# A change to a kernel

A Trainium2 kernel in Tile for eight cores. Each change is traced through the code before it is run; then its result is given, and at the end why.

## The inputs

From the reference program:

~~~python
D_MODEL = 1024
BATCH = 1
SEQ = 512
DEPTH = 2
GRID_W = 64
CTX_LEN = 256
RET_HEADS = 4
RET_DIM = 64
RET_W = RET_HEADS * RET_DIM
RET_CHUNK = 128
MLA_HEADS = 8
MLA_NOPE = 64
MLA_ROPE = 32
MLA_V = 64
MLA_Q_RANK = 256
MLA_KV_RANK = 128
MLA_W = MLA_HEADS * MLA_V
POOL_GROUPS = 4
POOL_WINDOWS = (2, 4, 8, 16)
POOL_W = D_MODEL - RET_W - MLA_W
POOL_GDIM = POOL_W // POOL_GROUPS
MIX_W = RET_W + MLA_W + POOL_W
IN_SIZES = (RET_W, RET_W, RET_W, RET_W, MLA_Q_RANK, MLA_KV_RANK, MLA_ROPE, POOL_W)
IN_W = sum(IN_SIZES)
D_FF = 4 * D_MODEL
Q_BLOCK = 128
ROPE_BASE = 10000.0
EPS = 1e-6
kernel_name = "hybrid_retention_mla_pool_dit"
_drawn_inputs = setup_float32
def setup_float32(seed: int = 0) -> dict:
    key = jax.random.key(0)
    ks = jax.random.split(key, 20)
    f32 = jnp.float32
    def nrm(k, shape, fan_in):
        return jax.random.normal(k, shape, f32) * (fan_in ** -0.5)
    def gain(k, shape):
        return 1.0 + 0.02 * jax.random.normal(k, shape, f32)
    base = 1.0 - 2.0 ** (-5.0 - jnp.arange(RET_HEADS, dtype=f32))
    logit = jnp.log(base) - jnp.log1p(-base)
    ret_decay_logit = jnp.broadcast_to(logit, (DEPTH, 2, RET_HEADS)) + 0.1 * jax.random.normal(ks[12], (DEPTH, 2, RET_HEADS), f32)
    return {
        "x": jax.random.normal(ks[0], (BATCH, SEQ, D_MODEL), f32),
        "c": jax.random.normal(ks[1], (BATCH, D_MODEL), f32),
        "ctx": jax.random.normal(ks[2], (BATCH, CTX_LEN, D_MODEL), f32),
        "c_ctx": jax.random.normal(ks[3], (D_MODEL,), f32),
        "w_ada": nrm(ks[4], (DEPTH, D_MODEL, 6 * D_MODEL), D_MODEL),
        "b_ada": 0.01 * jax.random.normal(ks[5], (DEPTH, 6 * D_MODEL), f32),
        "norm_mix": gain(ks[6], (DEPTH, D_MODEL)),
        "w_in": nrm(ks[7], (DEPTH, D_MODEL, IN_W), D_MODEL),
        "q_norm": gain(ks[8], (DEPTH, MLA_Q_RANK)),
        "w_uq": nrm(ks[9], (DEPTH, MLA_Q_RANK, MLA_HEADS * (MLA_NOPE + MLA_ROPE)), MLA_Q_RANK),
        "kv_norm": gain(ks[10], (DEPTH, MLA_KV_RANK)),
        "w_ukv": nrm(ks[11], (DEPTH, MLA_KV_RANK, MLA_HEADS * (MLA_NOPE + MLA_V)), MLA_KV_RANK),
        "ret_decay_logit": ret_decay_logit,
        "w_pool": nrm(ks[13], (DEPTH, POOL_GROUPS, POOL_GDIM, POOL_GDIM), POOL_GDIM),
        "pool_scale": 1.0 + 0.1 * jax.random.normal(ks[14], (DEPTH, POOL_W), f32),
        "w_out": nrm(ks[15], (DEPTH, MIX_W, D_MODEL), MIX_W),
        "norm_mlp": gain(ks[16], (DEPTH, D_MODEL)),
        "w_ff1": nrm(ks[17], (DEPTH, D_MODEL, D_FF), D_MODEL),
        "w_ff2": nrm(ks[18], (DEPTH, D_FF, D_MODEL), D_FF),
        "norm_final": gain(ks[19], (D_MODEL,)),
    }
def setup_float32(seed=0):
    import zlib
    import numpy as np
    out = dict(_drawn_inputs(seed))
    spreads = {}
    factors = {'norm_mix': 4.255, 'q_norm': 8.0, 'kv_norm': 8.0, 'norm_mlp': 2.839, 'norm_final': 2.899}
    for name, (base, spread) in spreads.items():
        noise = np.random.default_rng([zlib.crc32(name.encode()), seed]).standard_normal(out[name].shape)
        drawn = base * np.exp(spread * noise) if base else spread * noise
        out[name] = __import__('jax').numpy.asarray(drawn.astype(out[name].dtype))
    for name, factor in factors.items():
        out[name] = (out[name] * factor).astype(out[name].dtype)
    return out
def setup_inputs():
    return {k: jnp.asarray(v).astype(jnp.bfloat16) for k, v in setup_float32(0).items()}
~~~

## The kernel

This version passes the check below. Parts that the changes do not touch are left out, as marked.

~~~python
from contextlib import ExitStack
import numpy as np
import concourse.bass as bass
from concourse import mybir
from concourse.masks import make_identity
BF = mybir.dt.bfloat16
F32 = mybir.dt.float32
H16 = mybir.dt.float16
A = mybir.AluOpType
AF = mybir.ActivationFunctionType
X = mybir.AxisListType.X
EPS = 1e-6
def input_shard_spec():
    ax = ("core_a", "core_b", "hbm")
    return {
        "x": (None, ax, None),
        "ctx": (None, ax, None),
        "c": (None, ax),
        "c_ctx": (ax,),
        "w_ada": (None, ax, None),
        "w_ff1": (None, None, ax),
        "w_ff2": (None, ax, None),
    }
def _f16(a):
    return np.ascontiguousarray(a).astype(np.float16)
def _angles(dim):
    n = dim // 4
    inv = 10000.0 ** (-np.arange(n, dtype=np.float64) / n)
    t = np.arange(512)
    row, col = t // 64, t % 64
    return np.concatenate([row[:, None] * inv, col[:, None] * inv], axis=-1)
# ... lines 32 to 64 left out
def kernel(tc, ins, outs):
# ... lines 66 to 82 left out
    V, S, T, G, SP = nc.vector, nc.scalar, nc.tensor, nc.gpsimd, nc.sync
    sync_dep = mybir.DependencyInfo(mybir.DependencyClass.Sync, mybir.DependencyReason.DATA)
    pid = nc.partition_id()
    hf = pid // 4
    hd = pid % 4
    def after(i, *deps):
        for d in deps:
            tc.add_manual_dep(i.ins, d.ins.name, sync_dep, reason="pace")
        return i
    WARM = {3: 3}
    nps = [0]
    hot = [0]
    def heat(n):
        hot[0] = n
    def fill(t):
        n, hot[0] = hot[0], 0
        for _ in range(WARM.get(nps[0], 0) + n):
            T.matmul(t[:, 0:512], lhsT=wz[:, 0:128], rhs=wz[:], start=True, stop=True)
        nps[0] += 1
        return t
    def pA():
        return fill(psa.tile([128, 1024], F32, name=f"pA{nps[0]}_", tag="A"))
    def pB():
        return fill(psb.tile([128, 512], F32, name=f"pB{nps[0]}_", tag="B"))
    def st(shape, dt, name, l=""):
        return sb.tile(shape, dt, name=f"{name}{l}", tag=name)
    es.enter_context(tc.manual_schedule())
    rows1 = sb.tile([128, 128], BF, name="rows1")
    rows2 = sb.tile([14, 128], BF, name="rows2")
    crow = sb.tile([2, 128], BF, name="crow")
    ada = sb.tile([128, 6144], BF, name="ada")
    xt = sb.tile([96, 1024], BF, name="xt")
    wAg = sb.tile([128, 8, 256], BF, name="wAg")
    wAc = sb.tile([128, 8, 416], BF, name="wAc")
    wB = sb.tile([128, 8, 256], BF, name="wB")
    wuq = sb.tile([128, 2, 128], BF, name="wuq")
    wukv = sb.tile([128, 128], BF, name="wukv")
    wout = sb.tile([128, 8, 1024], BF, name="wout")
    w1 = sb.tile([128, 8, 512], BF, name="w1")
    w2 = sb.tile([128, 4, 1024], BF, name="w2")
    tabqk = sb.tile([128, 1024], H16, name="tabqk")
    tabq = sb.tile([128, 512], H16, name="tabq")
    tabk = sb.tile([128, 64], H16, name="tabk")
    perm = sb.tile([128, 128], H16, name="perm")
    band = sb.tile([128, 1280], H16, name="band")
    hbase = sb.tile([128, 2], F32, name="hbase")
    dec = sb.tile([1, 16], BF, name="dec")
    pscale = sb.tile([128, 2], BF, name="pscale")
    wpool = sb.tile([64, 2, 64], BF, name="wpool")
    def win(l):
        return ins["w_in"][l].rearrange("(k p) n -> p k n", p=128)
    def load_wac(l, k0, k1):
        return SP.dma_start(out=wAc[:, k0:k1], in_=win(l)[:, k0:k1, 1024:1440])
    def load_wag(l):
        return SP.dma_start(out=wAg[:], in_=win(l)[:, :, 768:1024])
    def load_wb(l, c, src):
        return SP.dma_start(out=wB[:, :, c:c + 64], in_=win(l)[:, :, bass.ds(hd * 64 + src, 64)])
    def load_small(l):
        src = ins["w_uq"][l].rearrange("(k p) n -> p k n", p=128)
        a = SP.dma_start(out=wuq[:, :, 0:96], in_=src[:, :, bass.ds(pid * 96, 96)])
        b = SP.dma_start(out=wukv[:], in_=ins["w_ukv"][l, :, bass.ds(pid * 128, 128)])
        return a, b
    def load_wout(l, i):
        src = ins["w_out"][l]
        if i < 2:
            return SP.dma_start(out=wout[0:64, 4 * i:4 * i + 4, :], in_=src[256 + 256 * i:512 + 256 * i, :].rearrange("(r p) n -> p r n", p=64))
        off = hf * 768 if i == 2 else 768 - hf * 768
        return SP.dma_start(out=wout[64:128, 4 * i - 8:4 * i - 4, :], in_=src[bass.ds(off, 256), :].rearrange("(r p) n -> p r n", p=64))
    def load_w1(l, k0, k1):
        return SP.dma_start(out=w1[:, k0:k1, :], in_=ins["w_ff1"][l].rearrange("(k p) n -> p k n", p=128)[:, k0:k1, :])
    def load_w2(l, k0, k1):
        return SP.dma_start(out=w2[:, k0:k1, :], in_=ins["w_ff2"][l].rearrange("(k p) n -> p k n", p=128)[:, k0:k1, :])
    def load_ada(l, j0, j1):
        return SP.dma_start(out=ada[:, j0 * 1024:j1 * 1024], in_=ins["w_ada"][l, :, j0 * 1024:j1 * 1024])
# ... lines 157 to 162 left out
    SP.dma_start(out=xt[64:96, :], in_=ins["ctx"][0])
    SP.dma_start(out=hbase[:], in_=d_base[bass.ds(pid, 1)].rearrange("o p n -> (o p) n"))
    SP.dma_start(out=rows1[0:96, :], in_=ins["b_ada"][:, :].rearrange("l (r p) -> (l r) p", p=128))
    SP.dma_start(out=rows1[96:112, :], in_=ins["norm_mix"][:, :].rearrange("l (r p) -> (l r) p", p=128))
    SP.dma_start(out=rows1[112:128, :], in_=ins["norm_mlp"][:, :].rearrange("l (r p) -> (l r) p", p=128))
    ident = sb.tile([128, 128], BF, name="ident")
    make_identity(nc, ident[:])
    eps = sb.tile([128, 1], F32, name="eps")
    V.memset(eps[:], EPS)
    wz = sb.tile([128, 512], BF, name="wz")
    V.memset(wz[:], 0.0)
    ones = {}
    for n in (1024, 256, 128, 64):
        ones[n] = sb.tile([128, 128], BF, name=f"ones{n}")
        V.memset(ones[n][:], 1.0 / n)
    one_row = sb.tile([1, 128], BF, name="one_row")
    V.memset(one_row[:], 1.0)
    mxz = sb.tile([128, 6, 97], H16, name="mxz")
    vv = sb.tile([128, 6, 128], H16, name="vv")
    mxa = sb.tile([128, 2, 4], F32, name="mxa")
    hL = sb.tile([128, 8, 512], H16, name="hL")
    hC = sb.tile([128, 8, 256], H16, name="hC")
    cL = sb.tile([128, 3, 512], H16, name="cL")
    cC = sb.tile([128, 3, 256], H16, name="cC")
    kf = sb.tile([128, 768], H16, name="kf")
    mixr = [sb.tile([128, 8, t], H16, name=f"mixr{t}") for t in (96, 64)]
    rcb = sb.tile([128, 8, 32], H16, name="rcb")
    rbc = [(mixr[1][:], rcb[:]), (mixr[0][:, :, 0:64], None)]
    LATP = ((0, 3), (3, 6), (6, 8))
    CTXP = ((0, 4), (4, 8))
    ffrL = [sb.tile([128, 8, (b - a) * 64], H16, name=f"ffrL{a}") for a, b in LATP]
    ffrC = [sb.tile([128, 8, (b - a) * 32], H16, name=f"ffrC{a}") for a, b in CTXP]
    modg = [sb.tile([128, 8, n], F32, name=f"modg{i}") for i, n in enumerate((32, 64, 96))]
    ofin = [wout[:, j, :].rearrange("p (b c) -> p b c", b=8) for j in range(4)]
    rcol = sb.tile([128, 1], F32, name="rcol")
    shared = [rcb[:], rcol[:], hL[:], hC[:], cL[:], cC[:], kf[64:96], wout[:]] + [t[:] for t in mixr + ffrL + ffrC + modg]
    io = sb.tile([128, 1280], H16, name="io")
    G.iota(io[:, 0:1024].rearrange("p (a b) -> p a b", a=4), [[-128, 4], [1, 256]], base=0, channel_multiplier=-1, allow_small_or_imprecise_dtypes=True)
    G.iota(io[:, 1024:1280].rearrange("p (a b) -> p a b", a=2), [[-128, 2], [1, 128]], base=0, channel_multiplier=-1, allow_small_or_imprecise_dtypes=True)
    iof = sb.tile([128, 512], H16, name="iof")
    G.iota(iof[:].rearrange("p (a b) -> p a b", a=2), [[-128, 2], [1, 256]], base=256, channel_multiplier=-1, allow_small_or_imprecise_dtypes=True)
    iob = sb.tile([128, 512], H16, name="iob")
# ... lines 205 to 210 left out
    def send(dst, src, repeat=None, rearrange=None, sync=None, sizes=None):
        s = sems.pop(0)
        inc = cc.remote_dma_broadcast_einops(dst, src, remote_sem=s, repeat=repeat, rearrange=rearrange, sizes=sizes)
        trig = cc.last_trigger
        cc.wait_inc(s, inc, acquire=[dst if sync is None else sync])
        return trig
    def send_tok(dst, src):
        n = dst.shape[2]
        return send(dst.rearrange("p k (r t) -> p k r t", r=8), src, repeat="R p k t -> S p k R t", sync=dst)
    pt = psb.tile([128, 144], BF, name="ptr", tag="B")
    T.transpose(pt[:, 142:144], crow[:], ident[0:2, 0:2])
    cT = sb.tile([128, 144], F32, name="cT")
    V.tensor_copy(cT[:, 142:144], pt[:, 142:144])
    cT2 = sb.tile([128, 14], F32, name="cT2")
    nfin = cT2[:, 0:8]
    sc = sb.tile([128, 2], F32, name="sc")
# ... lines 227 to 229 left out
    scb = sb.tile([128, 2], H16, name="scb")
    V.tensor_tensor(scb[:], sc[:], cT[:, 142:144], A.mult)
    modf = [sb.tile([128, 6, 8, 2], F32, name=f"modf{l}") for l in range(2)]
    ms_inst = []
    def mods_mm(j0, j1, act=False, dst=None):
        p = pB()
        n = (j1 - j0) * 16
        for m in range(j0 * 8, j1 * 8):
            o = (m - j0 * 8) * 2
            T.matmul(p[:, o:o + 2], lhsT=ada[:, m * 128:(m + 1) * 128], rhs=scb[:], start=True, stop=True)
        ms = st([128, n], F32, f"ms{n}") if dst is None else dst
        o = 0 if dst is None else j0 * 16
        ms_inst.append((S.copy if act else V.tensor_copy)(ms[:, o:o + n], p[:, 0:n]))
        return ms
    def mods_ag(dst, ms):
        return send(dst[:], ms[:], repeat="R p f -> S p R f")
    def mods_send(j0, j1, dst, act=False):
        return mods_ag(dst, mods_mm(j0, j1, act))
    def mods_recv(l, j0, j1, dst):
        mods_sum(l, j0, j1, dst)
        mods_bias(l, j0, j1)
    def mods_sum(l, j0, j1, dst):
        mv = modf[l][:, j0:j1].rearrange("p j k g -> p (j k g)")
        V.tensor_reduce(mv, dst[:].rearrange("p r c -> p c r"), axis=X, op=A.add)
    def mods_bias(l, j0, j1):
        n = (j1 - j0) * 16
        m3 = modf[l][:, j0:j1].rearrange("p j k g -> p (j k) g")
        bb = cT[:, 48 * l + j0 * 8:48 * l + j1 * 8].unsqueeze(2).to_broadcast([128, n // 2, 2])
        V.tensor_tensor(m3, m3, bb, A.add)
    def make_gain(l, j, c0, name):
        g = sb.tile([128, 8, 2], F32, name=name)
        nb = cT[:, c0:c0 + 8].unsqueeze(2).to_broadcast([128, 8, 2])
        V.scalar_tensor_tensor(g[:], modf[l][:, j], 1.0, nb, A.add, A.mult)
        return g
    TT = (64, 32)
    C0 = (0, 64)
    x = [sb.tile([128, 8, n], F32, name=f"x{n}") for n in TT]
    xg = [sb.tile([128, 8, n], F32, name=f"xg{n}") for n in TT]
    sq = [sb.tile([128, 8, n], BF, name=f"sq{n}") for n in TT]
    h = [sb.tile([128, 8, n], H16, name=f"h{n}") for n in TT]
    def build_lg():
        pd = pB()
        T.matmul(pd[:, 0:16], lhsT=one_row[:], rhs=dec[:], start=True, stop=True)
        V.tensor_copy(dsel[:].unsqueeze(2), pd[:, 0:16].rearrange("p (a h) -> p a h", h=4)[:, :, bass.ds(hd, 1)])
        S.activation(dab[:], dsel[:], AF.Abs)
        S.activation(dab[:], dab[:], AF.Exp, scale=-1.0)
        S.activation(dab[:], dab[:], AF.Ln, bias=1.0)
    def build_lg2():
        V.tensor_scalar(nlg[:], lg[:], -1.0, None, A.mult)
        V.tensor_scalar(lgb[:], lg[:], hbase[:, 0:1], None, A.mult)
        lgb1 = lgb[:].rearrange("p (l d) -> p l d", d=2)[:, :, 1]
        V.tensor_scalar(lgb1, lgb1, -1.0, None, A.mult)
    dsel = sb.tile([128, 4], F32, name="dsel")
    dab = sb.tile([128, 4], F32, name="dab")
    lg = sb.tile([128, 4], F32, name="lg")
    nlg = sb.tile([128, 4], F32, name="nlg")
    lgb = sb.tile([128, 4], F32, name="lgb")
    dpos = sb.tile([128, 1280], H16, name="dpos")
    def build_pos(op, dst):
        for lo, hi, c in ((0, 1024, 0), (1024, 1280, 1)):
            V.tensor_scalar(dst[:, lo:hi], io[:, lo:hi], hbase[:, c:c + 1], 0.0, A.add, op)
    D = [sb.tile([128, 1792], H16, name="D")] * 2
    E1 = sb.tile([128, 1280], H16, name="E1")
    E2 = sb.tile([128, 1280], H16, name="E2")
    E3 = sb.tile([128, 1024], H16, name="E3")
    def decay_exp_a(l):
        n = 1280 if l == 0 else 1024
        S.activation(E1[:, 0:n], dpos[:, 0:n], AF.Exp, scale=lg[:, 2 * l:2 * l + 1])
        S.activation(E2[:, 0:n], io[:, 0:n], AF.Exp, scale=nlg[:, 2 * l + 1:2 * l + 2])
    def decay_exp_b(l, part=0):
        if part == 0:
            S.activation(E3[:, 0:512], iof[:], AF.Exp, scale=lg[:, 2 * l:2 * l + 1], bias=lgb[:, 2 * l:2 * l + 1])
        else:
            S.activation(E3[:, 512:1024], iob[:], AF.Exp, scale=lg[:, 2 * l + 1:2 * l + 2], bias=lgb[:, 2 * l + 1:2 * l + 2])
    def decay_mul(l):
        e = G
        e.tensor_tensor(D[l][:, 0:1024], E1[:, 0:1024], E2[:, 0:1024], A.mult)
        if l == 0:
            e.tensor_tensor(D[l][:, 1536:1792], E1[:, 1024:1280], E2[:, 1024:1280], A.mult)
    def decay_add(l):
        G.tensor_tensor(D[l][:, 1024:1536], E3[:, 0:512], E3[:, 512:1024], A.add)
    mods_send(0, 2, modg[0])
    after(load_wac(0, 0, 4), ms_inst[0])
    load_wac(0, 4, 8)
    SP.dma_start(out=rows2[0:8, :], in_=ins["norm_final"][:].rearrange("(r p) -> r p", p=128))
# ... lines 315 to 317 left out
    load_wb(0, 64, 256)
    SP.dma_start(out=tabk[64:128, :], in_=d_kpe[bass.ds(pid, 1)].rearrange("o p n -> (o p) n"))
    px = psa.tile([128, 8, 64], BF, name="px", tag="A")
    px2 = psa.tile([128, 8, 32], BF, name="px2", tag="A")
# ... lines 322 to 326 left out
    def rstd0(g):
        c = slice(C0[g], C0[g] + TT[g])
        for k in range(8):
            T.matmul(pn[:, c], lhsT=ones[1024][:], rhs=sq[g][:, k, :], start=k == 0, stop=k == 7)
        S.activation(r0[g][:], pn[:, c], AF.Ln, bias=eps[:])
        S.activation(r0[g][:], r0[g][:], AF.Exp, scale=-0.5)
    def norm0(g):
        V.tensor_tensor(xg[g][:], x[g][:], r0[g][:].unsqueeze(1).to_broadcast([128, 8, TT[g]]), A.mult)
# ... lines 335 to 343 left out
    V.scalar_tensor_tensor(lg[:], dsel[:], 0.0, dab[:], A.min, A.subtract)
    mods_sum(0, 0, 2, modg[0])
    norm0(0)
    mods_bias(0, 0, 2)
    rstd0(1)
    def norm_sq(g, k0, k1, gain, eng=None):
        S.activation(sq[g][:, k0:k1], x[g][:, k0:k1], AF.Square)
        (eng or V).tensor_tensor(xg[g][:, k0:k1], x[g][:, k0:k1], gain[:, k0:k1, g:g + 1].to_broadcast([128, k1 - k0, TT[g]]), A.mult)
    def norm_sum(pn, g, k0, k1, off=None):
        o = C0[g] if off is None else off
        for k in range(k0, k1):
            T.matmul(pn[:, o:o + TT[g]], lhsT=ones[1024][:], rhs=sq[g][:, k, :], start=k == 0, stop=k == 7)
    def norm_rstd(pn, g, off=None):
        o = C0[g] if off is None else off
        r = st([128, TT[g]], F32, f"rn{g}")
        S.activation(r[:], pn[:, o:o + TT[g]], AF.Ln, bias=eps[:])
        S.activation(r[:], r[:], AF.Exp, scale=-0.5)
        return r
    def norm_apply(r, g, k0, k1, shift, out=True):
        shp = [128, k1 - k0, TT[g]]
        V.tensor_tensor(xg[g][:, k0:k1], xg[g][:, k0:k1], r[:].unsqueeze(1).to_broadcast(shp), A.mult)
        V.tensor_tensor(h[g][:, k0:k1], xg[g][:, k0:k1], shift[:, k0:k1, g:g + 1].to_broadcast(shp), A.add)
        dst = (hL, hC)[g]
        return send_tok(dst[:, k0:k1], h[g][:, k0:k1]) if out else None
    silug = sb.tile([128, 4, 96], H16, name="silug")
    def prep_weights(l):
        wk2 = st([128, 8, 64], BF, "wk2", l)
        V.tensor_copy(wk2[:, :, 0:32], wAc[:, :, 384:416])
        V.tensor_copy(wk2[:, :, 32:48], wAc[:, :, 400:416])
        V.tensor_copy(wk2[:, :, 48:64], wAc[:, :, 384:400])
        return wk2
    def prep_uq():
        V.tensor_copy(wuq[:, :, 96:112], wuq[:, :, 80:96])
        V.tensor_copy(wuq[:, :, 112:128], wuq[:, :, 64:80])
    def prep_vm0():
        wvm = sb.tile([128, 8], F32, name="wvm_0")
        wvt = sb.tile([128, 64], F32, name="wva", tag="xt")
        for k in range(4, 8):
            S.activation(wvt[:], wB[:, k, 128:192], AF.Copy, scale=1.0 / 64.0, accum_out=wvm[:, k:k + 1])
        buf = sb.tile([128, 4, 64], F32, name="wvt", tag="fsC4")
# ... lines 384 to 390 left out
    def prep_vm(l):
        wvm = st([128, 8], F32, "wvm", l)
        V.tensor_reduce(wvm[:], wB[:, :, 128:192], axis=X, op=A.add)
        V.tensor_scalar(wvm[:], wvm[:], 1.0 / 64.0, None, A.mult)
        return wvm
    def prep_v(l, wvm, eng):
        wvu = st([128, 8, 64], H16, "wvu", l)
        eng.tensor_tensor(wvu[:], wB[:, :, 128:192], wvm[:].unsqueeze(2).to_broadcast([128, 8, 64]), A.subtract)
        return wvu
    kt_inst = []
    wd = psa.tile([128, 1024], F32, name="wd", tag="A")
    def dum(n):
        for _ in range(n):
            T.matmul(wd[:, 0:512], lhsT=wz[:, 0:128], rhs=wz[:], start=True, stop=True)
# ... lines 405 to 410 left out
        def pk_mm(k0, k1):
            for k in range(k0, k1):
                T.matmul(pk[0:64, 0:n], lhsT=wk2[:, k, :], rhs=h[g][:, k, :], start=k == 0, stop=k == 7)
# ... lines 414 to 430 left out
    def own_stage(l, g, wk2):
        return own_red(l, g, own_mm(l, g, wk2))
# ... lines 433 to 460 left out
    def gate_stage(l):
        gate_act(l, gate_mm(l))
    def gate_mm(l):
        pg = pB()
        for i in range(2):
            for g in range(2 - l):
                for k in range(8):
                    T.matmul(pg[:, i * 128 + C0[g]:i * 128 + C0[g] + TT[g]], lhsT=wAg[:, k, i * 128:i * 128 + 128], rhs=h[g][:, k, :], start=k == 0, stop=k == 7)
        return pg
    def gate_act(l, pg):
        Tq = 96 if l == 0 else 64
        pgv = pg[:, 0:256].rearrange("p (i t) -> p i t", t=128)[:, :, 0:Tq]
        sg_ = st([128, 2, 96], F32, "sg", l)
        sg = sg_[:, :, 0:Tq]
        S.activation(sg, pgv, AF.Exp, scale=-1.0)
        S.activation(sg, sg, AF.Ln, bias=1.0)
        S.activation(sg, sg, AF.Exp, scale=-1.0)
        sv = silug[64:128, :, 0:Tq].rearrange("p (i e) t -> p e i t", e=2)
        for e in range(2):
            V.tensor_tensor(sv[:, e], pgv[e * 64:e * 64 + 64], sg[e * 64:e * 64 + 64], A.mult)
# ... lines 481 to 483 left out
    def qk_mm(M, k0, k1):
        if k0 == 0:
            M.qk = pB()
        for k in range(k0, k1):
            T.matmul(M.qk[:], lhsT=wB[:, k, 0:128], rhs=hL[:, k, :], start=k == 0, stop=k == 7)
    def qk_evac(M):
        l = M.l
        M.qks = st([128, 512], H16, "qks", l)
        S.copy(M.qks[:], M.qk[:])
        M.qh = st([64, 384], H16, "qh", l)
        M.kh = st([64, 768], H16, "kh", l)
    def qk_lat(M):
        qk_mm(M, 0, 8)
        qk_evac(M)
    def rope_a(M, eng=V):
        M.rt1 = st([128, 512], H16, "rt1", M.l)
        eng.tensor_tensor(M.rt1[:], M.qks[:], tabqk[:, 0:512], A.mult)
    def qk_rope(M):
        qk_perm(M)
        qk_rot(M)
    def qk_perm(M):
        M.pp = pp = pB()
        T.matmul(pp[:], lhsT=perm[:], rhs=M.qks[:], start=True, stop=True)
    def qk_rot(M):
        rt2 = st([128, 512], H16, "rt2", M.l)
        V.tensor_tensor(rt2[:], M.pp[:], tabqk[:, 512:1024], A.mult)
        M.rt2 = rt2
    def rope_b(M):
        rt1, rt2 = M.rt1, M.rt2
        V.tensor_tensor(M.qh[:, 0:256], rt1[0:64, bass.ds(hf * 256, 256)], rt2[0:64, bass.ds(hf * 256, 256)], A.add)
        V.tensor_tensor(M.kh[:, 0:512], rt1[64:128, :], rt2[64:128, :], A.add)
    def qk_ctx(M):
        qk = pB()
        for k in range(8):
            T.matmul(qk[:, 0:256], lhsT=wB[:, k, 0:128], rhs=hC[:, k, :], start=k == 0, stop=k == 7)
        S.copy(M.kh[:, 512:768], qk[64:128, 0:256])
        if M.l == 0:
            S.mul(M.qh[:, 256:384], qk[0:64, bass.ds(hf * 128, 128)], 0.125)
    def v_proj(M, t0, t1):
        vu = pB()
        for e, t in ((e, t) for e in range(2) for t in range(t0, t1)):
            for k in range(8):
                lt = hL[:, k, t * 128:t * 128 + 128] if t < 4 else hC[:, k, t * 128 - 512:t * 128 - 384]
                c = (t - t0) * 128 + (64 if e == 0 else 0)
                T.matmul(vu[:, c:c + 64], lhsT=lt, rhs=wB[:, k, 192:256] if e == 0 else M.wvu[:, k, :], start=k == 0, stop=k == 7)
        S.copy(M.vus[:, t0:t1], vu[:, 0:(t1 - t0) * 128].rearrange("p (a b) -> p a b", b=128))
    def mla_lat(M, mid=None):
# ... lines 531 to 539 left out
        for t in range(4):
            T.matmul(pv[:, t * 64:t * 64 + 64], lhsT=cL[:, 2, t * 128:t * 128 + 128], rhs=wukv[:, 64:128], start=True, stop=True)
        M.qf = st([128, 768], H16, "qf", l)
        qt = st([128, 512], H16, "qt", l)
        S.mul(M.qf[:, 0:512], qa[:], qscale)
        V.tensor_tensor(qt[64:128, :], M.qf[64:128, 0:512], tabq[64:128, :], A.mult)
        V.tensor_tensor(M.qf[64:96, 0:512], qt[64:96, :], qt[96:128, :], A.add)
        S.copy(kf[0:64, 0:512], kn[0:64, :])
        S.copy(vv[:, 0:4, 0:64], pv[:, 0:256].rearrange("p (a b) -> p a b", b=64))
    def mla_ctx(M):
        kn = pB()
        T.matmul(kn[0:64, 0:256], lhsT=wukv[:, 0:64], rhs=cC[:, 2, :], start=True, stop=True)
        S.copy(kf[0:64, 512:768], kn[0:64, 0:256])
        if M.l == 0:
            qa = pB()
            for m in range(2):
                T.matmul(qa[:, 0:256], lhsT=wuq[:, m, :], rhs=cC[:, m, :], start=m == 0, stop=m == 1)
            S.mul(M.qf[0:96, 512:768], qa[0:96, 0:256], qscale)
        pv = pB()
        for t in range(2):
            T.matmul(pv[:, t * 64:t * 64 + 64], lhsT=cC[:, 2, t * 128:t * 128 + 128], rhs=wukv[:, 64:128], start=True, stop=True)
        S.copy(vv[:, 4:6, 0:64], pv[:, 0:128].rearrange("p (a b) -> p a b", b=64))
    def mixview(t, l, lo, hi):
        Tq = 96 if l == 0 else 64
        return t[lo:hi, 0:4 * Tq].rearrange("p (r t) -> p r t", t=Tq)
    def pool_stage(M):
        l = M.l
        n = 384 if l == 0 else 256
        pp = pB()
        pv = mixview(pp, l, 0, 64)
        for t in range(4):
            T.matmul(pv[:, :, 0:64], lhsT=M.vus[:, t, 64:128], rhs=band[:, t * 256:t * 256 + 256].rearrange("p (r t) -> p r t", t=64), start=t == 0, stop=t == 3)
        if l == 0:
            for t in range(2):
                T.matmul(pv[:, :, 64:96], lhsT=M.vus[:, 4 + t, 64:128], rhs=band[:, 1024 + t * 128:1152 + t * 128].rearrange("p (r t) -> p r t", t=32), start=t == 0, stop=t == 1)
        pls = st([64, 384], H16, "pls", l)
        V.tensor_copy(pls[:, 0:n], pp[0:64, 0:n])
        if l == 0:
            V.tensor_copy(pscf[64:128, :], pscale[64:128, :])
        M.pls = pls
    def pool_out(M):
        l = M.l
        n = 384 if l == 0 else 256
        py = pB()
        T.matmul(py[64:128, 0:n], lhsT=wpool[:, l, :], rhs=M.pls[:, 0:n], start=True, stop=True)
        V.tensor_scalar(M.mix[64:128, bass.ds(4 - hf * 4, 4), :], mixview(py, l, 64, 128), pscf[64:128, l:l + 1], None, A.mult)
    def scores(M, t):
        s = pA()
        lq = M.qf[0:96, t * 128:t * 128 + 128]
        if t < 4:
            T.matmul(s[:, 0:512], lhsT=lq, rhs=kf[0:96, 0:512], start=True, stop=True)
            T.matmul(s[:, 512:768], lhsT=lq, rhs=kf[0:96, 512:768], start=True, stop=True)
        else:
            T.matmul(s[:, 0:256], lhsT=lq, rhs=kf[0:96, 512:768], start=True, stop=True)
        n = 768 if t < 4 else 256
        V.tensor_reduce(mxz[:, t, 96:97], s[:, 0:n], axis=X, op=A.max)
    def scores_lat(M, i):
        s = pA()
        for u in range(2):
            t = 2 * i + u
            T.matmul(s[:, u * 512:u * 512 + 512], lhsT=M.qf[0:96, t * 128:t * 128 + 128], rhs=kf[0:96, 0:512], start=True, stop=True)
        V.tensor_reduce(mxa[:, 0, 2 * i:2 * i + 2], s[:].rearrange("p (u k) -> p u k", u=2), axis=X, op=A.max)
    def scores_ctx(M, i):
        s = pB()
        for u in range(2):
            t = 2 * i + u
            T.matmul(s[:, u * 256:u * 256 + 256], lhsT=M.qf[0:96, t * 128:t * 128 + 128], rhs=kf[0:96, 512:768], start=True, stop=True)
        V.tensor_reduce(mxa[:, 1, 2 * i:2 * i + 2], s[:].rearrange("p (u k) -> p u k", u=2), axis=X, op=A.max)
        V.tensor_tensor(mxz[:, 2 * i:2 * i + 2, 96], mxa[:, 0, 2 * i:2 * i + 2], mxa[:, 1, 2 * i:2 * i + 2], A.max)
    def max_row(M, i):
        p = pB()
        for u in range(2):
            T.matmul(p[0:97, u * 128:u * 128 + 128], lhsT=mxz[:, 2 * i + u, :], rhs=ident[:], start=True, stop=True)
        S.mul(M.qf[96:97, i * 256:i * 256 + 256], p[96:97, 0:256], -1.0)
    def probs(M, i, jp):
        p = pB()
        for u in range(2):
            j = 2 * jp + u
            T.matmul(p[:, u * 256:u * 256 + 256], lhsT=kf[0:97, j * 128:j * 128 + 128], rhs=M.qf[0:97, i * 256:i * 256 + 256], start=True, stop=True)
        pv = p[:].rearrange("p (u q) -> p u q", u=2)
        if i < 2:
            S.activation(M.PT[i][:, 2 * jp:2 * jp + 2, :], pv, AF.Exp)
        else:
            S.activation(M.PTc[:], pv, AF.Exp)
    def pv_mm(M, i, mid=None):
        po = M.pos[i] = (pA() if i < 2 else pB())[:, 0:256]
        if i < 2:
            for t in range(6):
                if t == 4 and mid:
                    mid()
                T.matmul(po, lhsT=vv[:, t, :], rhs=M.PT[i][:, t, :], start=t == 0, stop=t == 5)
        else:
            for t in range(2):
                T.matmul(po, lhsT=vv[:, 4 + t, :], rhs=M.PTc[:, t, :], start=t == 0, stop=t == 1)
    def pv_ln(M, i):
        S.activation(M.rl[i][64:128, :], M.pos[i][64:128], AF.Ln)
    def pv_out(M, i):
        pv_ln(M, i)
        return pv_fin(M, i)
    def pv_fin(M, i):
        po = M.pos[i]
        rl = M.rl[i][64:128, :]
        S.activation(rl, rl, AF.Exp, scale=-1.0)
        if i < 2:
            dst, n = M.mix[0:64, 4 * i:4 * i + 4, 0:64], 64
        else:
            dst, n = M.mix[0:64, :, 64:96], 32
        return V.tensor_tensor(dst, po[0:64].rearrange("p (r t) -> p r t", t=n), rl.rearrange("p (r t) -> p r t", t=n), A.mult)
    def ret_scores(M, i):
        s = pB()
        if i < 3:
            for u in range(2):
                t = 2 * i + u
                T.matmul(s[:, u * 256:u * 256 + 256], lhsT=M.kh[:, t * 128:t * 128 + 128], rhs=M.qh[:, 0:256], start=True, stop=True)
            V.tensor_tensor(M.SA[:, i * 512:i * 512 + 512], s[:], D[M.l][:, i * 512:i * 512 + 512], A.mult)
        else:
            for u in range(2):
                T.matmul(s[:, u * 128:u * 128 + 128], lhsT=M.kh[:, 512 + u * 128:640 + u * 128], rhs=M.qh[:, 256:384], start=True, stop=True)
            V.tensor_tensor(M.SA[:, 1536:1792], s[:, 0:256], D[M.l][:, 1536:1792], A.mult)
    def ret_pv(M):
        L0 = M.l == 0
        M.pr = pr = pB()
        pv = mixview(pr, M.l, 64, 128)
        for t in range(6):
            T.matmul(pv[:, :, 0:64], lhsT=M.vus[:, t, 0:64], rhs=M.SA[:, t * 256:t * 256 + 256].rearrange("p (r t) -> p r t", t=64), start=t == 0, stop=t == 5)
        if L0:
            for t in range(2):
                T.matmul(pv[:, :, 64:96], lhsT=M.vus[:, 4 + t, 0:64], rhs=M.SA[:, 1536 + t * 128:1664 + t * 128].rearrange("p (r t) -> p r t", t=32), start=t == 0, stop=t == 1)
    def ret_sq(M):
        n, pr = 384 if M.l == 0 else 256, M.pr
        M.sqr = st([128, 384], BF, "sqr", M.l)
        S.activation(M.sqr[64:128, 0:n], pr[64:128, 0:n], AF.Square)
    def ret_out(M):
        ret_mm(M)
        ret_fin(M)
    def ret_mm(M):
        n = 384 if M.l == 0 else 256
        M.pw = pw = pB()
        T.matmul(pw[64:128, 0:n], lhsT=ones[64][64:128, 0:64], rhs=M.sqr[64:128, 0:n], start=True, stop=True)
    def ret_ln(M):
        n, pw = 384 if M.l == 0 else 256, M.pw
        M.rr = rr = st([128, 384], F32, "rr", M.l)
        S.activation(rr[64:128, 0:n], pw[64:128, 0:n], AF.Ln, bias=eps[64:128])
    def ret_fin(M):
        ret_ln(M)
        ret_end(M)
    def ret_end(M):
        n, rr = 384 if M.l == 0 else 256, M.rr
        S.activation(rr[64:128, 0:n], rr[64:128, 0:n], AF.Exp, scale=-0.5)
        mix, pr = M.mix, M.pr
        V.tensor_tensor(mix[64:128, bass.ds(hf * 4, 4), :], mixview(pr, M.l, 64, 128), mixview(rr, M.l, 64, 128), A.mult)
    def new_mix(l):
        M = Mix()
        M.l = l
        M.pos = {}
        M.mix = st([128, 8, 96 if l == 0 else 64], H16, f"mix{l}")
        M.vus = st([128, 6, 128], H16, "vus", l)
        M.PT = [st([128, 6, 256], H16, f"PT{i}", l) for i in range(2)]
        M.PTc = st([128, 2, 256], H16, "PTc", l) if l == 0 else None
        M.SA = st([128, 1792], H16, "SA", l)
        M.rl = [st([128, 256], F32, f"rl{i}", l) for i in range(3 - l)]
        return M
    def attend0(M, mods_a, mods_red, mods_b):
        scores(M, 0)
        scores(M, 1)
        rope_a(M)
        qk_ctx(M)
        qk_perm(M)
        scores(M, 2)
        max_row(M, 0)
        qk_rot(M)
        rope_b(M)
        heat(1)
        scores(M, 3)
        for jp in range(3):
            probs(M, 0, jp)
        decay_exp_b(0, 1)
        decay_add(0)
        v_proj(M, 0, 2)
        max_row(M, 1)
        ret_scores(M, 0)
        scores(M, 4)
        scores(M, 5)
        for jp in range(3):
            probs(M, 1, jp)
        v_proj(M, 2, 4)
        ret_scores(M, 1)
        max_row(M, 2)
        mods_a()
        probs(M, 2, 2)
        ret_scores(M, 2)
        ret_scores(M, 3)
        v_proj(M, 4, 6)
        pv_mm(M, 2)
        ret_pv(M)
        pool_stage(M)
        pv_out(M, 2)
        ret_sq(M)
        def ret_pool():
            ret_mm(M)
            pool_out(M)
        pv_mm(M, 0, ret_pool)
        ret_ln(M)
        pv_ln(M, 0)
        pv_mm(M, 1)
        mods_red()
        ret_end(M)
        send(mixr[0][64:128], M.mix[64:128], rearrange="R p S f -> S p R f")
        pv_fin(M, 0)
        trig = pv_out(M, 1)
        pg = gate_mm(0)
        send(mixr[0][0:64], M.mix[0:64], rearrange="R p S f -> S p R f")
        gain2, shf = mods_b()
        gate_act(0, pg)
        heat(6)
        return trig, gain2, ffn_bias(0, shf)
    def attend1(M):
        scores_ctx(M, 0)
        scores_ctx(M, 1)
        qk_perm(M)
        v_proj(M, 2, 3)
        max_row(M, 0)
        v_proj(M, 3, 4)
        qk_ctx(M)
        probs(M, 0, 0)
        max_row(M, 1)
        qk_rot(M)
        rope_b(M)
        probs(M, 0, 1)
        ret_scores(M, 0)
        probs(M, 0, 2)
        probs(M, 1, 0)
        ret_scores(M, 1)
        ret_scores(M, 2)
        probs(M, 1, 1)
        v_proj(M, 4, 6)
        probs(M, 1, 2)
        ret_pv(M)
        pool_stage(M)
        ret_sq(M)
        def ret_pool():
            ret_mm(M)
            pool_out(M)
        pv_mm(M, 0, ret_pool)
        ret_ln(M)
        pv_ln(M, 0)
        pv_mm(M, 1)
        ret_end(M)
        send(mixr[1][64:128], M.mix[64:128], rearrange="R p S f -> S p R f")
        pv_fin(M, 0)
        pv_ln(M, 1)
        pv_fin(M, 1)
        return send(mixr[1][0:64], M.mix[0:64], rearrange="R p S f -> S p R f")
    def out_proj(l, gain2):
        L0 = l == 0
        Tq = 96 if L0 else 64
        gs = (0, 1) if L0 else (0,)
        mr = mixr[l]
        V.tensor_tensor(mr[64:128, bass.ds(hf * 4, 4), :], mr[64:128, bass.ds(hf * 4, 4), :], silug[64:128, :, 0:Tq], A.mult)
        heat(0)
        for mp in range(4):
            po = pB()
            ks = slice(2 * mp, 2 * mp + 2)
            for u in range(2):
                m = 2 * mp + u
                for r in range(8):
                    T.matmul(po[:, u * 128:u * 128 + Tq], lhsT=wout[:, r, m * 128:m * 128 + 128], rhs=mr[:, r, :], start=r == 0, stop=r == 7)
            for g in gs:
                for u in range(2):
                    m = 2 * mp + u
                    V.scalar_tensor_tensor(x[g][:, m], po[:, u * 128 + C0[g]:u * 128 + C0[g] + TT[g]], modf[l][:, 2, m, g:g + 1], x[g][:, m], A.mult, A.add)
                eng = V if mp == 3 and g == 0 else G
                eng.tensor_tensor(h[g][:, ks], x[g][:, ks], gain2[:, ks, g:g + 1].to_broadcast([128, 2, TT[g]]), A.mult)
                if g == 0:
                    send_tok(hL[:, ks], h[0][:, ks])
                S.activation(sq[g][:, ks], x[g][:, ks], AF.Square)
    def ffn_norm(l):
        trig = None
        for g in range(2 - l):
            pn = pB()
            norm_sum(pn, g, 0, 8, off=0)
            r = st([128, TT[g]], F32, f"rn{g}")
            S.activation(r[:], pn[:, 0:TT[g]], AF.Ln, bias=eps[:])
            rh = st([128, TT[g]], H16, f"rh{g}", l)
            S.activation(rh[:], r[:], AF.Exp, scale=-0.5)
            send(rbc[l][g], rh[:], repeat="R p f -> S p R f", sync=rbc[l][g])
            if l == 0 and g == 0:
                trig = send_tok(hC[:], h[1][:])
        return trig
    def bias_shift(l, eng=V):
        shf = st([128, 8, 2], H16, "shf", l)
        eng.tensor_copy(shf[:], modf[l][:, 3])
        return shf
    def ffn_bias(l, shf):
        p = pB()
        for m in range(4):
            for k in range(8):
                T.matmul(p[:, 2 * m:2 * m + 2], lhsT=w1[:, k, m * 128:m * 128 + 128], rhs=shf[:, k, :], start=k == 0, stop=k == 7)
        b = st([128, 8], F32, "b16", l)
        S.mul(b[:], p[:, 0:8], 1.0 / 16.0)
        return b
    def ffn_scale(l, m, g, p):
        t = st([128, 512], H16, ("rt1", "rt2")[m % 2], f"_f{l}{m}{g}")
        tv = t[:, 0:8 * TT[g]]
        V.tensor_tensor(tv.rearrange("p (r t) -> p r t", r=8), p.rearrange("p (r t) -> p r t", r=8), rbc[l][g], A.mult)
        return tv
    def relu2a(act, m, g, p, b):
        c = slice(0, 512) if g == 0 else slice(512, 768)
        t = ffn_scale(0, m, g, p)
        S.activation(act[:, m, c], t, AF.Relu, scale=1.0 / 16.0, bias=b[:, 2 * m + g:2 * m + g + 1])
    def relu2b(act, m, g):
        c = slice(0, 512) if g == 0 else slice(512, 768)
        V.tensor_tensor(act[:, m, c], act[:, m, c], act[:, m, c], A.mult)
    def w1_piece(act, m, g, b):
        w1_mm(act, m, g, b)
        relu2b(act, m, g)
    def w1_mm(act, m, g, b):
        p = pB()
        n, src = (512, hL) if g == 0 else (256, hC)
        for k in range(8):
            T.matmul(p[:, 0:n], lhsT=w1[:, k, m * 128:m * 128 + 128], rhs=src[:, k, :], start=k == 0, stop=k == 7)
        relu2a(act, m, g, p[:, 0:n], b)
    def w1_head(l):
        pa = pA()
        trig = None
        if l:
            ffn_norm(l)
        for k in range(8):
            for m in range(2):
                T.matmul(pa[:, m * 512:m * 512 + 512], lhsT=w1[:, k, m * 128:m * 128 + 128], rhs=hL[:, k, :], start=k == 0, stop=k == 7)
            if k == 1 and l == 0:
                trig = ffn_norm(l)
                mods_mm(0, 2, dst=ms_next)
        return pa, trig
    def w2_piece(rhs, n, m, dst, scale, alt):
        p = pB()
        for k in range(4):
            T.matmul(p[:, 0:n], lhsT=w2[:, k, m * 128:m * 128 + 128], rhs=rhs(k), start=k == 0, stop=k == 3)
        pv = p[:, 0:n].rearrange("p (r t) -> p r t", r=8)
        if alt:
            return V.tensor_scalar(dst, pv, scale, None, A.mult)
        return S.activation(dst, pv, AF.Copy, scale=scale)
    def ff_send(dst, src):
        return send(dst, src.rearrange("p r m t -> p r (m t)"), rearrange="R p S f -> S p R f")
    def preadd(fr):
        V.tensor_tensor(fr[:, 0:4], fr[:, 0:4], fr[:, 4:8], A.add)
    def ff_reduce(fr, g, a, b, n, tok, m=8):
        pz = pA()
        for r in range(m):
            T.matmul(pz[:, 0:(b - a) * n], lhsT=ident[:], rhs=fr[:, r, :], start=r == 0, stop=r == m - 1)
        xv = x[g][:, a:b, tok:tok + n]
        V.tensor_tensor(xv, pz[:, 0:(b - a) * n].rearrange("p (m t) -> p m t", t=n), xv, A.add)
    def scale2(l):
        g2s = st([128, 8, 2], F32, "g2s", l)
        V.tensor_scalar(g2s[:], modf[l][:, 5], 256.0, None, A.mult)
        return g2s
    def ffn0(g2s, pa, fb):
        act = st([128, 4, 768], H16, "act", 0)
        M = new_mix(1)
        decay_exp_a(1)
        for m in range(2):
            relu2a(act, m, 0, pa[:, m * 512:m * 512 + 512], fb)
        decay_mul(1)
        w1_mm(act, 2, 0, fb)
        relu2b(act, 0, 0)
        relu2b(act, 1, 0)
        w1_mm(act, 3, 0, fb)
        mods_mm(2, 6, dst=ms_next)
        mods_ag(modg[2], ms_next)
        after(load_wb(1, 128, 512), ms_inst[-1])
        load_wb(1, 192, 1440)
        load_wac(1, 0, 8)
# ... lines 912 to 914 left out
        relu2b(act, 2, 0)
        w1_mm(act, 0, 1, fb)
        relu2b(act, 3, 0)
        w1_mm(act, 1, 1, fb)
        relu2b(act, 0, 1)
        w1_mm(act, 2, 1, fb)
        relu2b(act, 1, 1)
        w1_mm(act, 3, 1, fb)
        relu2b(act, 2, 1)
        relu2b(act, 3, 1)
        fsL = [st([128, 8, b - a, 64], H16, f"fsL{a}") for a, b in LATP]
        fsC = [st([128, 8, b - a, 32], H16, f"fsC{a}") for a, b in CTXP]
        cin = lambda k: act[:, k, 512:768]
        def ctx_w2(m):
            q = m // 4
            w2_piece(cin, 256, m, fsC[q][:, :, m - 4 * q], g2s[:, m, 1:2], False)
            if m % 4 == 3:
                ff_send(ffrC[q][:], fsC[q][:])
        pi = 0
        for m in range(8):
            a, b = LATP[pi]
            ev = w2_piece(lambda k: act[:, k, 0:512], 512, m, fsL[pi][:, :, m - a], g2s[:, m, 0:1], m in (1, 3, 5))
            if m == b - 1:
                trig_l = ff_send(ffrL[pi][:], fsL[pi][:])
                pi += 1
            if m == 2:
                after(load_w1(1, 0, 4), ev)
            if m == 7:
                after(load_w1(1, 4, 8), ev)
                load_wag(1)
            if m == 0:
                decay_exp_b(1, 0)
            if m == 1:
                mods_recv(1, 0, 6, modg[2])
                gain = make_gain(1, 1, 104, "gain1_1")
                gain_2 = make_gain(1, 4, 120, "gain2_1")
# ... lines 951 to 994 left out
        qk_mm(M, 2, 4)
        mla_lat(M, lambda: qk_mm(M, 4, 6))
        trig = own_stage(1, 1, wk2)
        send_tok(hC[:], h[1][:])
        scores_lat(M, 0)
# ... lines 1000 to 1005 left out
        v_proj(M, 1, 2)
        return M, trig, gain_2
    def ffn1_prep():
        g2row = sb.tile([128, 1024], F32, name="g2row", tag="wAg")
        for hh in range(2):
            p = pB()
            for bb in range(4):
                T.matmul(p[:, bb * 128:bb * 128 + 128], lhsT=g2r[:, 4 * hh + bb:4 * hh + bb + 1].to_broadcast([128, 128]), rhs=identh[:], start=True, stop=True)
            S.copy(g2row[:, hh * 512:hh * 512 + 512], p[:])
        p = pB()
        T.transpose(p[:, 0:128], nftf[:].rearrange("p k t -> p (k t)"), ident32[:])
        nft = sb.tile([128, 128], F32, name="nft")
        S.copy(nft[:], p[:, 0:128])
        return g2row, nft
    def ffn1(b, g2row, nft):
        act = st([128, 4, 768], H16, "act", 1)
        def relu_a(m, p):
            tj = ffn_scale(1, m, 0, p).rearrange("p (s j t) -> p s j t", s=8, j=4)
            av = act[:, m, 0:512].rearrange("p (j s t) -> p s j t", j=4, s=8)
            S.activation(av, tj, AF.Relu, scale=1.0 / 16.0, bias=b[:, 2 * m:2 * m + 1])
        def relu_b(m):
            av = act[:, m, 0:512]
            V.tensor_tensor(av, av, av, A.mult)
        xf = sb.tile([128, 4, 8, 16], F32, name="xf")
# ... lines 1030 to 1046 left out
        xr = sb.tile([128, 512], F32, name="xr")
        S.copy(xr[:], px[:])
        fs = [sb.tile([128, 1024], H16, name=f"fsF{j}", tag=("fsL0", "fsL3", "fsL6", "fsC0")[j]) for j in range(4)]
# ... lines 1050 to 1052 left out
        def w2m(p, j, hh, ks, mid=None):
            for k in ks:
                if mid and k == 3:
                    mid()
                T.matmul(p[:], lhsT=act[:, k, j * 128:j * 128 + 128], rhs=w2[:, k, hh * 512:hh * 512 + 512], start=k == 0, stop=k == 3)
            return p
        def w2t(j, hh, p=None, mid=None):
            p = w2m(pB(), j, hh, range(4), mid) if p is None else w2m(p, j, hh, (3,))
            c = slice(hh * 512, hh * 512 + 512)
            V.tensor_tensor(fs[j][:, c], p[:], g2row[:, c], A.mult)
            if j == 3:
                send_cols(c)
            elif hh == 1:
                send(fr[j], fs[j][:], rearrange="R (S t) f -> S (R t) f", sizes={"t": 16})
        def send_cols(c):
            send(fr[3][:, c], fs[3][:, c], rearrange="R (S t) f -> S (R t) f", sizes={"t": 16}, sync=fr[3][:, c])
        def w2q(q):
            p = pB()
            c = slice(q * 256, q * 256 + 256)
            for k in range(4):
                T.matmul(p[:, 0:256], lhsT=act[:, k, 384:512], rhs=w2[:, k, c], start=k == 0, stop=k == 3)
            V.tensor_tensor(fs[3][:, c], p[:, 0:256], g2row[:, c], A.mult)
            send_cols(c)
        zp = {}
        def red_x(j):
            zp[j] = z = pA()
            T.matmul(z[:, 0:128], lhsT=ident32[:], rhs=xr[:, j * 128:j * 128 + 128], start=True, stop=False)
        def red(j):
            red_mm(j, 0, 8)
            red_sq(j)
        def red_mm(j, b0, b1):
            if b0 == 0 and j < 3:
                zp[j] = pA()
            z = zp[j]
            for b in range(b0, b1):
                T.matmul(z[:, 0:128], lhsT=sel[:, 112 - 16 * b:240 - 16 * b], rhs=fr[j][:, b * 128:b * 128 + 128], start=b == 0 and j < 3, stop=b == 7)
        trig3 = []
        def red_sq(j):
            z = zp[j]
            ss = st([128, 1], F32, f"ss{j}")
            s2 = st([128, 128], F32, f"s2{j % 2}")
            xt_[j] = sb.tile([128, 128], F32 if j < 3 else H16, name=f"xt{j}")
            if j == 3:
                V.tensor_tensor(xt_[j][:], z[:, 0:128], nft[:], A.mult)
                send(raw.rearrange("p (b c) -> p b c", b=8), xt_[3][:], repeat="R (b t) c -> S (R t) b c", sizes={"t": 16}, sync=raw)
            else:
                V.tensor_tensor(xt_[j][:], z[:, 0:128], xr[:, j * 128:j * 128 + 128], A.add)
            S.activation(s2[:], z[:, 0:128] if j == 3 else xt_[j][:], AF.Square, accum_out=ss[:])
            zs[j] = ss
        def rstd_ln(j):
            z = pB()
            T.matmul(z[:, 0:1], lhsT=avg[:], rhs=zs[j][:], start=True, stop=True)
            r = st([128, 1], F32, f"rf{j}")
            S.activation(r[:], z[:, 0:1], AF.Ln, bias=eps[:])
            return r
        def rstd_exp(r):
            trig3[:] = [S.activation(r[:], r[:], AF.Exp, scale=-0.5)]
            return r
        def rstd(j):
            return rstd_exp(rstd_ln(j))
        raw = hL[:, 0:2, :].rearrange("p a t -> p (a t)")
        def fin(j, r):
            fo = st([128, 128], BF, f"fo{j}")
            V.scalar_tensor_tensor(fo[:], xt_[j][:], r, nft[:], A.mult, A.mult)
            send(ofin[j], fo[:], repeat="R (b t) c -> S (R t) b c", sizes={"t": 16})
        def fin_last():
            r = rstd(3)
            send(rcol[:], r[0:16, :], repeat="R t c -> S (R t) c")
            V.tensor_scalar(wout[:, 3, 0:640], raw[:, 0:640], rcol[:], None, A.mult)
            S.activation(wout[:, 3, 640:1024], raw[:, 640:1024], AF.Copy, scale=rcol[:])
        ph = [w2m(pB(), j, hh, range(3)) for j, hh in ((0, 0), (0, 1), (1, 0))]
        w2t(0, 0, ph[0])
        w2t(0, 1, ph[1])
        w2t(1, 0, ph[2])
        w2t(1, 1)
        w2t(2, 0)
        red(0)
        rs = {}
        w2t(2, 1)
        r0 = rstd(0)
        red(1)
        fin(0, r0[:])
        w2t(3, 0)
        r1 = rstd(1)
        w2q(2)
        w2q(3)
        fin(1, r1[:])
        red(2)
        red_x(3)
        red_mm(3, 0, 8)
        r2 = rstd_ln(2)
        red_sq(3)
        rstd_exp(r2)
        fin(2, r2[:])
        fin_last()
        ov = outs[0][0].rearrange("(r j t) n -> j r t n", j=4, t=16)
        for j in range(4):
            i = SP.dma_start(out=ov[j], in_=wout[:, j, :])
            if j == 1:
                after(i, trig3[0])
    pscf = sb.tile([128, 2], F32, name="pscf")
    gain1 = make_gain(0, 1, 96, "gain1_0")
    def affine(eng, g, k):
        gk, sk = gain1[:, k, g:g + 1], modf[0][:, 0, k, g:g + 1]
        if eng is S:
            S.activation(h[g][:, k], xg[g][:, k], AF.Identity, scale=gk, bias=sk)
        else:
            eng.tensor_scalar(h[g][:, k], xg[g][:, k], gk, sk, A.mult, A.add)
    def affine_v(g, k0, k1):
        shp = [128, k1 - k0, TT[g]]
        V.tensor_tensor(xg[g][:, k0:k1], xg[g][:, k0:k1], gain1[:, k0:k1, g:g + 1].to_broadcast(shp), A.mult)
        V.tensor_tensor(h[g][:, k0:k1], xg[g][:, k0:k1], modf[0][:, 0, k0:k1, g:g + 1].to_broadcast(shp), A.add)
    affine(G, 0, 6)
    affine(S, 0, 4)
    affine(S, 0, 5)
    affine_v(0, 0, 4)
    trig_h = send_tok(hL[:, 0:4], h[0][:, 0:4])
    affine(V, 0, 7)
    send_tok(hL[:, 4:8], h[0][:, 4:8])
    S.activation(E1[:], dpos[:], AF.Exp, scale=lg[:, 0:1])
    V.tensor_copy(x[1][:], px2[:])
    wk2 = prep_weights(0)
    norm0(1)
    affine_v(1, 0, 8)
    build_pos(A.min, io)
    after(load_small(0)[0], trig_h)
    SP.dma_start(out=tabq[64:128, :], in_=d_q[:, :])
    SP.dma_start(out=perm[:], in_=d_perm[:, :])
    parts = own_mm(0, 0, wk2)
    pt2 = psb.tile([128, 14], BF, name="ptr2", tag="B")
    T.transpose(pt2[:], rows2[:], ident[0:14, 0:14])
    S.copy(cT2[:], pt2[:])
    trig_c = own_red(0, 0, parts, build_lg2)
    dum(1)
    trig_c = own_stage(0, 1, wk2)
    after(load_wb(0, 128, 512), trig_c)
    SP.dma_start(out=tabqk[:], in_=d_qk[:, :])
    load_wb(0, 192, 1440)
    prep_uq()
    M = new_mix(0)
    S.activation(E2[:], io[:], AF.Exp, scale=nlg[:, 1:2])
    decay_mul(0)
    send_tok(hC[:], h[1][:])
    qk_mm(M, 0, 6)
    mla_lat(M)
    qk_mm(M, 6, 8)
    mla_ctx(M)
    qk_evac(M)
    decay_exp_b(0, 0)
    M.wvu = prep_v(0, prep_vm0(), G)
    load_ada(0, 2, 4)
    load_ada(0, 4, 6)
    SP.dma_start(out=band[:], in_=d_band[bass.ds(pid, 1)].rearrange("o p n -> (o p) n"))
    load_wag(0)
    for l in range(2):
        SP.dma_start(out=pscale[64:128, l:l + 1], in_=ins["pool_scale"][l, bass.ds(hd * 64, 64)].unsqueeze(1))
        SP.dma_start(out=wpool[:, l, :], in_=ins["w_pool"][l, bass.ds(hd, 1)].rearrange("o p n -> (o p) n"))
    load_w1(0, 0, 8)
    load_wout(0, 0)
    sel = sb.tile([128, 240], H16, name="sel")
    avg = sb.tile([128, 128], F32, name="avg")
    ident32 = sb.tile([128, 128], F32, name="ident32")
    identh = sb.tile([128, 128], H16, name="identh")
    def mods_a():
        mods_send(2, 6, modg[1], True)
        load_wout(0, 1)
        after(load_wout(0, 2), ms_inst[-1])
        load_wout(0, 3)
    def mods_b():
        mods_bias(0, 2, 6)
        return make_gain(0, 4, 112, "gain2_0"), bias_shift(0)
    ms_next = sb.tile([128, 96], F32, name="ms96")
    trig_mix, gain2, fb = attend0(M, mods_a, lambda: mods_sum(0, 2, 6, modg[1]), mods_b)
    after(load_ada(1, 0, 2), trig_mix)
    out_proj(0, gain2)
    pa, trig_h2 = w1_head(0)
    after(load_ada(1, 2, 4), trig_h2)
    load_ada(1, 4, 6)
    load_w2(0, 0, 2)
    load_w2(0, 2, 4)
    G.tensor_copy(ident32[:], ident[:])
    G.tensor_copy(identh[:], ident[:])
    M, trig, gain2 = ffn0(scale2(0), pa, fb)
    after(load_wout(1, 0), trig)
    for i in range(1, 4):
        load_wout(1, i)
    load_w2(1, 0, 4)
    g2r = sb.tile([128, 8], H16, name="g2r")
    G.tensor_scalar(g2r[:], modf[1][:, 5, :, 0], 256.0, None, A.mult)
    shf = bias_shift(1, G)
    nftf = sb.tile([128, 8, 16], F32, name="nftf")
    G.tensor_copy(nftf[:], nfin.unsqueeze(2).to_broadcast([128, 8, 16]))
    attend1(M)
    heat(4)
    b1 = ffn_bias(1, shf)
    prep = ffn1_prep()
    out_proj(1, gain2)
    ffn1(b1, *prep)
    es.close()
~~~

## The check

Each version is built for the chip and then run in the instruction-level simulator with its race detector on. The run must end, and the outputs must be finite and agree with the reference within bounds. A version can fail by a data race, a semaphore race, a deadlock, NaN or inf, wrong values, a read of memory that it has not written, or a refusal by the build. The simulator fills memory that was never written with NaN and refuses most reads of bytes that still belong to an earlier tile. Tile gives a tile its slot at its first write; tiles of one tag take their slots in the order in which the code first writes them, while other ready work may be reordered; a deadlock over slots is found when the kernel is built.

## Change 1, to the kernel above

~~~diff
--- before.py
+++ after.py
@@ -687,7 +687,7 @@
         n, rr = 384 if M.l == 0 else 256, M.rr
         S.activation(rr[64:128, 0:n], rr[64:128, 0:n], AF.Exp, scale=-0.5)
         mix, pr = M.mix, M.pr
-        V.tensor_tensor(mix[64:128, bass.ds(hf * 4, 4), :], mixview(pr, M.l, 64, 128), mixview(rr, M.l, 64, 128), A.mult)
+        return V.tensor_tensor(mix[64:128, bass.ds(hf * 4, 4), :], mixview(pr, M.l, 64, 128), mixview(rr, M.l, 64, 128), A.mult)
     def new_mix(l):
         M = Mix()
         M.l = l
@@ -743,7 +743,7 @@
         pv_ln(M, 0)
         pv_mm(M, 1)
         mods_red()
-        ret_end(M)
+        trig_r = ret_end(M)
         send(mixr[0][64:128], M.mix[64:128], rearrange="R p S f -> S p R f")
         pv_fin(M, 0)
         trig = pv_out(M, 1)
@@ -752,7 +752,7 @@
         gain2, shf = mods_b()
         gate_act(0, pg)
         heat(6)
-        return trig, gain2, ffn_bias(0, shf)
+        return trig_r, trig, gain2, ffn_bias(0, shf)
     def attend1(M):
         scores_ctx(M, 0)
         scores_ctx(M, 1)
@@ -1217,12 +1217,12 @@
         mods_send(2, 6, modg[1], True)
         load_wout(0, 1)
         after(load_wout(0, 2), ms_inst[-1])
-        load_wout(0, 3)
     def mods_b():
         mods_bias(0, 2, 6)
         return make_gain(0, 4, 112, "gain2_0"), bias_shift(0)
     ms_next = sb.tile([128, 96], F32, name="ms96")
-    trig_mix, gain2, fb = attend0(M, mods_a, lambda: mods_sum(0, 2, 6, modg[1]), mods_b)
+    trig_ret, trig_mix, gain2, fb = attend0(M, mods_a, lambda: mods_sum(0, 2, 6, modg[1]), mods_b)
+    after(load_wout(0, 3), trig_ret)
     after(load_ada(1, 0, 2), trig_mix)
     out_proj(0, gain2)
     pa, trig_h2 = w1_head(0)
~~~

### Trace

1. Diff, hunk by hunk.
 - `ret_end` now returns the instruction that writes `mix[64:128, bass.ds(hf * 4, 4), :]`; its operands are the same.
 - `attend0` binds that object as `trig_r`.
 - `attend0` returns four values instead of three.
 - `mods_a` loses `load_wout(0, 3)`, and the caller issues it after `attend0`, under `after(..., trig_ret)`. The buffer touched is `wout[64:128, 4:8, :]`; no PSUM bank, pool tag or shape changes.

2. Are the Python values sound? `trig_r = ret_end(M)` is assigned before `return trig_r, trig, gain2, ffn_bias(0, shf)`. The single caller shown unpacks `trig_ret, trig_mix, gain2, fb`, four names for four values in matching order. `ret_fin` and `attend1` call `ret_end` and drop its result. `after` needs `d.ins.name`; the returned object comes from `V.tensor_tensor`, the same builder whose result `pv_fin` returns and `after(load_ada(1, 0, 2), trig_mix)` uses. On the other side, `load_wout` returns the `SP.dma_start` object for i = 3, so `i.ins` exists. No name is left unbound.

3. Which bytes does the moved DMA write, and who reads them first? The four loads of layer 0 are:
 - i=0: partitions 0:64, blocks 0:4.
 - i=1: partitions 0:64, blocks 4:8.
 - i=2: partitions 64:128, blocks 0:4.
 - i=3: partitions 64:128, blocks 4:8.
 The first reader is `lhsT=wout[:, r, m * 128:m * 128 + 128]` in `out_proj(0, gain2)`. For r=0 it needs i=0 and i=2; for r=4 and r=7 it needs i=1 and i=3. The new call stands before `out_proj(0, gain2)` in the code, so the load is recorded as writer before the matmuls are recorded as readers, and Tile gives the matmuls their wait on the DMA. There is no unwritten read.

4. Did anything between the old and the new place use `wout`? What follows `mods_a()` in `attend0` is `probs`, `ret_scores`, `v_proj`, `pv_mm`, `ret_pv`, `pool_stage`, `pv_out`, `ret_sq`, `ret_mm`, `pool_out`, `ret_ln`, `pv_ln`, `mods_red`, `ret_end`, `pv_fin`, the two `mixr[0]` sends, `gate_mm`, `mods_b`, `gate_act`, `heat` and `ffn_bias`. They read `kf`, `wB`, `vv`, `band`, `wAg`, `w1` and others, never `wout`. The move crosses no reader or writer of these bytes.

5. Could a peer's remote write hit the later load? `wout` is in `shared` because `ofin[j]`, to which `fin` sends, holds final output. Remote writes to it come only from `fin`, inside `ffn1`. A sender reaches `fin` after sums that need the layer-1 data of all eight cores, and each core makes that data behind its own `out_proj(0)`, which waits for this load. Layer 1 then refills the buffer through `load_wout(1, i)`, under `after(load_wout(1, 0), trig)`, an unchanged place. The delay does not reach those writes.

6. SP queue neighbours. Before: `load_wout(0, 1)`, `load_wout(0, 2)` with the `ms_inst[-1]` wait, `load_wout(0, 3)`, then `load_ada(1, 0, 2)` with `trig_mix`. No explicit SP load lies in `attend0` after `mods_a`, so the order among those loads is the same now; only a wait is added. `ms_inst[-1]` is still evaluated inside `mods_a`, right after `mods_send(2, 6, modg[1], True)`, so it names the same copy. The removed line carried no explicit wait of its own.

7. Can the added wait close a cycle? SP now waits for the V multiply in `ret_end`. That multiply needs `M.pr` (from `M.vus`, `M.SA`) and `rr`, built from earlier loads such as `load_wb(0, 192, 1440)`; those on SP are all ahead of the moved load. None needs `wout[64:128, 4:8]`. The next load waits for `trig_mix`, the later V instruction from `pv_out(M, 1)`, so the two waits follow V's order. Anything behind SP, including the triggers of later sends if they were there, comes after `ret_end` in the code. The graph runs forward only, with no deadlock.

8. Semaphores and legality. The Trainium skill's DMA page says only a full increment of 16 means that the data landed, and that issue on one queue does not order DMAs. Nothing relies on queue order: the four loads write disjoint regions and the matmuls wait on completions that Tile generates. The new edge is of Sync class, as the other `after` edges are. The source `bass.ds(off, 256)` has off = 768 at hf=0 and 0 at hf=1, both inside 1024 rows. Shapes match: 64 partitions, four blocks, 1024 columns.

9. Weighing. The left-out lines, including the unseen parts of `own_mm` and `mla_lat`, do not decide this move. The riskiest access is the later write of `wout[64:128, 4:8, :]` ahead of the `out_proj(0)` matmuls; the placement `after(load_wout(0, 3), trig_ret)` before `out_proj(0, gain2)` closes it. No fault was found, and a pass is expected.

Verdict before the run: it passes the check (chance of passing: 95 in 100).

### Result

The version passed the check.

## Why change 1 passed

A near version read memory that it had not written, or went out of bounds:

~~~text
concourse.bass_interp.WorkerFailure: Worker process crashed during simulation: 2 (exit code 1), 3 (exit code 1), 4 (exit code 1), 7 (exit code 1), 8 (exit code 1)
Worker 2 raised RuntimeError: Attempt to read data for sbuf tensor w1_123 (id: 17) accessed memory that's uninitialized
(The other workers' errors are in this exception's `raised`, and on stderr.)
~~~

From that version to this one:

~~~diff
--- before.py
+++ after.py
@@ -1208,5 +1208,5 @@
         SP.dma_start(out=pscale[64:128, l:l + 1], in_=ins["pool_scale"][l, bass.ds(hd * 64, 64)].unsqueeze(1))
         SP.dma_start(out=wpool[:, l, :], in_=ins["w_pool"][l, bass.ds(hd, 1)].rearrange("o p n -> (o p) n"))
-    load_w1(0, 0, 4)
+    load_w1(0, 0, 8)
     load_wout(0, 0)
     sel = sb.tile([128, 240], H16, name="sel")
@@ -1218,5 +1218,4 @@
         load_wout(0, 1)
         after(load_wout(0, 2), ms_inst[-1])
-        load_wout(0, 3)
     def mods_b():
         mods_bias(0, 2, 6)
@@ -1224,5 +1223,5 @@
     ms_next = sb.tile([128, 96], F32, name="ms96")
     trig_ret, trig_mix, gain2, fb = attend0(M, mods_a, lambda: mods_sum(0, 2, 6, modg[1]), mods_b)
-    after(load_w1(0, 4, 8), trig_ret)
+    after(load_wout(0, 3), trig_ret)
     after(load_ada(1, 0, 2), trig_mix)
     out_proj(0, gain2)
~~~

The weakest place is the new position of `load_wout(0, 3)`, after all of `attend0`. A load recorded behind its first reader gives that reader nothing to wait for. Its bytes, `wout[64:128, 4:8, :]`, are first read by the matmuls of `out_proj(0, gain2)`. The line `after(load_wout(0, 3), trig_ret)` stands before that call, so Tile orders the matmuls behind the DMA. Nothing printed in `attend0` reads `wout`. The extra wait is on the multiply of `ret_end`, which does not need those rows, so no cycle forms in the printed lines.

The near version put `after(load_w1(0, 4, 8), trig_ret)` at the same spot and loaded only `load_w1(0, 0, 4)` early. But `attend0` ends with `ffn_bias(0, shf)`, whose loop `for k in range(8)` takes `lhsT=w1[:, k, m * 128:m * 128 + 128]`. Blocks 4 to 7 were read in code order before any write. The message names `w1_123` as uninitialized; it names no instruction, so `ffn_bias` is the likely reader, and it is the first one printed. Here `load_w1(0, 0, 8)` fills all eight blocks before `attend0`. The deciding rule comes from the code: the load must precede its first reader in trace order.

On a chip. No chip run of this version is shown, and a pass in the simulator leaves that open.

The trace in hindsight. The forecast was right. Step 3 decided it: it listed the four `wout` regions, found the first reader in `out_proj(0, gain2)`, and placed the moved load before it; step 4 closed the interval between the old and new places. Step 5's "Remote writes to it come only from `fin`" rested partly on left-out lines, since the definition of `fr` is not printed. Step 7's remark on send triggers, "if they were there", was a guess about the queue. The pass settles the doubts on a cycle and on peer writes for the simulator.

To carry over. When a load is moved past a helper call, list every read inside that helper, its return expression included, and check that none touches the moved bytes: `wout` was not read in `attend0`, while `w1` was read by the `ffn_bias` in its return.
